# A change to a kernel

A Trainium2 kernel in raw Bass. Each change is traced through the code before it is run; then its result is given, and at the end why.

## The inputs

From the reference program:

~~~python
D_MODEL = 1024
BATCH = 1
SEQ = 1024
DEPTH = 2
DEC_BATCH = 8
DEC_SEQ = 16
PAST_LEN = 256
CHUNK = 64
QBLOCK = 128
N_GROUPS = 4
GROUP_W = D_MODEL // N_GROUPS
MIX_W = N_GROUPS * GROUP_W
EPS = 1e-6
MLA_H = 4
MLA_DN = 64
MLA_DR = 32
MLA_DV = GROUP_W // MLA_H
MLA_R = 128
ROPE_THETA = 10000.0
DIFF_H = 4
DIFF_DH = GROUP_W // (2 * DIFF_H)
SGU_H = 4
SGU_CHUNK = 128
SGU_DC = GROUP_W // SGU_H
GDN_H = 4
GDN_DK = GROUP_W // GDN_H
GDN_DV = GROUP_W // GDN_H
GDN_CONV = 4
GDN_CHUNK = 64
D_FF = 2816
FFN_CONV = 3
T5_BUCKETS = 32
T5_MAX_DIST = 128
IN_COLS = (MLA_H * (MLA_DN + MLA_DR), MLA_R, MLA_DR,
           2 * DIFF_H * DIFF_DH, 2 * DIFF_H * DIFF_DH, 2 * DIFF_H * DIFF_DH,
           GROUP_W, GROUP_W,
           3 * GROUP_W, GROUP_W, GDN_H, GDN_H)
D_IN = sum(IN_COLS)
kernel_name = 'hybrid_streaming_encoder_step'
~~~

The reference program's inputs, by name, type and shape:

~~~text
x_prompt: float32 [1, 1024, 1024]
x_sample: float32 [8, 16, 1024]
cache_mla_latent: float32 [2, 8, 256, 128]
cache_mla_krope: float32 [2, 8, 256, 32]
cache_diff_k: float32 [2, 8, 256, 4, 2, 32]
cache_diff_v: float32 [2, 8, 256, 4, 64]
state_gdn_conv: float32 [2, 8, 3, 768]
state_gdn_s: float32 [2, 8, 4, 64, 64]
state_ffn_conv: float32 [2, 8, 2, 5632]
t5_table: float32 [32, 4]
final_g: float32 [1024]
norm1_g: float32 [2, 1024]
w_in: float32 [2, 1024, 2856]
mla_lat_g: float32 [2, 128]
mla_w_uk: float32 [2, 128, 4, 64]
mla_w_uv: float32 [2, 128, 4, 64]
diff_lam_q1: float32 [2, 32]
diff_lam_k1: float32 [2, 32]
diff_lam_q2: float32 [2, 32]
diff_lam_k2: float32 [2, 32]
diff_sub_g: float32 [2, 64]
sgu_ln_g: float32 [2, 256]
sgu_ln_b: float32 [2, 256]
sgu_w: float32 [2, 4, 128, 128]
sgu_b: float32 [2, 4, 128]
gdn_conv_w: float32 [2, 4, 768]
gdn_a_log: float32 [2, 4]
gdn_dt_bias: float32 [2, 4]
gdn_norm_g: float32 [2, 64]
w_out: float32 [2, 1024, 1024]
norm2_g: float32 [2, 1024]
ffn_w_up: float32 [2, 1024, 5632]
ffn_conv_w: float32 [2, 3, 5632]
ffn_w_down: float32 [2, 2816, 1024]
~~~

## The kernel

This version passes the check below. Parts that the changes do not touch are left out, as marked.

~~~python
from contextlib import ExitStack, contextmanager
import concourse.bass as bass
from concourse import mybir
F32 = mybir.dt.float32
F32R = mybir.dt.float32r
ALU = mybir.AluOpType
ACT = mybir.ActivationFunctionType
AX_X = mybir.AxisListType.X
P = 128
DEPTH = 2
D_MODEL, SEQ, DEC_BATCH, DEC_SEQ, PAST = 1024, 1024, 8, 16, 256
SAMPLE = DEC_BATCH * DEC_SEQ
TOK = SEQ + SAMPLE
KD = D_MODEL // P
TT = TOK // P
PT_TILES = SEQ // P
NB, BLK = 3, TOK // 3
HEADS, HD = 4, 64
MLA_DN, MLA_DR, MLA_R = 64, 32, 128
D_FF = 2816
FF_TILES = D_FF // P
GDN_TAPS, FFN_TAPS = 4, 3
# ... lines 23 to 26 left out
SM = slice(SEQ, TOK)
MLA_TILES, DIFF_TILES, SGU_TILES, GDN_TILES = 6, 4, 2, 8
MLA_AT, DIFF_AT, SGU_AT, GDN_AT = 0, 6, 10, 12
IN_TILES = 20
PC = {}
# ... lines 32 to 52 left out
class Link:
    def __init__(self, eng, sem):
        self.eng, self.sem, self.n = eng, sem, 0
    def __call__(self, ins):
        self.n += 1
        ins.then_inc(self.sem, 1)
        self.eng.wait_ge(self.sem, self.n)
WSLOTS, SSLOTS, SLOT = 2, 3, 1056
EARLY = 3
DQK_W, DV_AT, GDN_W, SV_AT, SU_AT, MLA_W, OUT_W, FFN_W = 0, 4, 6, 16, 18, 20, 24, 32
MLA_ORDER = (4, 5, 2, 3)
MLA_LATE = len(MLA_ORDER)
JOIN_TILES = GDN_TILES + 2
DIFF_ORDER = (2, 3, 0, 1)
# ... lines 67 to 83 stand in the diff
        slab = 212736 // 4
        top.enter_context(nc.sbuf_tensor("slab", [P, slab], F32))
        base = nc.sbuf_base - 4 * slab
        used = {}
        def at(name, shape, byte, dtype=F32):
            used[name] = used.get(name, 0) + 1
            size = 4
            for n in shape[1:]:
                size *= n
            byte = int(byte)
            assert byte % 32 == 0 and byte + size <= 4 * slab, (name, byte, size)
            return nc.alloc_sbuf_tensor_at(name if used[name] == 1 else f"{name}_{used[name]}", shape, dtype,
                                           offset=base + byte)
        def R(rows, more=0):
            return 49152 + int(rows * ROW) // 32 * 32 + more
# ... lines 99 to 105 left out
        wf = at("w_full", [P, WSLOTS, SLOT], 15360)
        ws = at("w_split", [P, SSLOTS, 2, SLOT], 15360 + WSLOTS * SLOT * 4, F32R)
# ... lines 108 to 143 left out
        gate_keep = nc.dram_tensor("gate_keep", (P, 2, TOK), F32, kind="Internal").ap()
        qn_keep = nc.dram_tensor("qn_keep", (P, 2, TOK), F32, kind="Internal").ap()
        y_keep = nc.dram_tensor("y_keep", (P, 6, TOK), F32, kind="Internal").ap()
        kq_keep = nc.dram_tensor("kq_keep", (2, P, PT_TILES, 2, 4, P), F32, kind="Internal").ap()
# ... lines 148 to 151 left out
        PS = top.enter_context(nc.psum_tensor("PS", [P, 8, 512], F32))
        keep_names = ("w_in0", "w_in1", "w_hi", "w_lo", "x_moved", "kept_out", "out_done", "y_moved", "split_kept0", "split_kept1", "states_out",
                      "prompt_out", "bias_kept", "row_kept0", "row_kept1")
        lsem = [top.enter_context(nc.semaphore(n)) for n in keep_names]
# ... lines 156 to 159 left out
        def G(name, a=0, b=None):
            lo, hi = PC[name]
# ... lines 162 to 164 left out
        def clear(sems):
            nums = sorted(s.num for s in sems)
            starts = [n for n in nums if n - 1 not in nums]
            for lo in starts:
                hi = lo
# ... lines 170 to 174 left out
        def stage(*names, also=()):
            with ExitStack() as st:
                sems = [st.enter_context(nc.semaphore(n)) for n in names]
# ... lines 178 to 180 left out
        f_tiles, f_ups = ffn_tiles()
        W_TILES = FFN_W + len(f_tiles)
        def w_source(l, n):
# ... lines 184 to 194 left out
            if n < MLA_W:
                return d["w_in"][l, SGU_AT + n - SU_AT], KD * P
            if n < OUT_W:
# ... lines 198 to 204 stand in the diff
                return
# ... lines 206 to 226 stand in the diff
            return pe.matmul(out, w_lo, a_hi, start=False, stop=last)
        def products(pe, at_n, tiles, ready, freed, owner):
            for n in range(tiles):
                pe.wait_ge(w_lod, at_n + n + 1)
                slot = (at_n + n) % SSLOTS
# ... lines 232 to 242 left out
        def token_products(pe, at_n, w, ready, freed):
            pe.wait_ge(w_lod, at_n + 2)
            for t in range(TT):
# ... lines 246 to 248 left out
                for k in range(KD):
                    slot, i = (at_n + k // 4) % SSLOTS, k % 4
                    w_hi, w_lo = (ws[:, slot, e, i * w:(i + 1) * w] for e in range(2))
# ... lines 252 to 382 left out
        def mla_stage(l):
# ... lines 384 to 386 left out
            with stage("mla_aux", "prod_ready", "freed_a", "freed_v", "lat_sq_ready", "lat_sum", "lat_ready", "kr_ready",
# ... lines 388 to 415 left out
                def _(pe):
                    for n in range(MLA_LATE):
                        pe.wait_ge(w_lod, MLA_W + n + 1)
                        slot = (MLA_W + n) % SSLOTS
# ... lines 420 to 862 left out
            def take(self, sems):
                self.zeroed, self.s0_in, self.decay_ready = sems
# ... lines 865 to 902 left out
        def head_norm_stage(parts, div, eps, prepare=None, sums_of=None, load=None, start=None):
# ... lines 904 to 1015 left out
        def sample_view(row, taps, off, n):
            w, s0 = conv_rows(taps)
            return row[:, s0:w].rearrange("p (b j) -> p b j", b=DEC_BATCH)[:, :, off:off + n]
# ... lines 1019 to 1367 left out
        def gdn_mix_stage(l, begun):
# ... lines 1369 to 1384 left out
            W = at("NT_and_T", [P, 3, HEADS, P], R(22, 20032))
# ... lines 1386 to 1397 left out
            with stage(*names) as (block, sems):
# ... lines 1399 to 1461 left out
                def _(pe):
# ... lines 1463 to 1536 left out
                    def scan(k, i):
# ... lines 1538 to 1585 left out
                        elif i == 1:
# ... lines 1587 to 1595 left out
                            for b in range(DEC_BATCH):
                                bc = slice(16 * b, 16 * b + 16)
                                for n in range(2):
                                    col = n * 64 + 16 * (b % 4)
                                    pe.matmul(PS[:, (6, 7)[b // 4], col:col + 16], Sb[:, b, n, :],
                                              qd[:, LAG, n, bc], start=(b % 4 == 0 and n == 0), stop=False,
                                              skip_group_check=True)
# ... lines 1603 to 1621 left out
                        if i == 5:
# ... lines 1623 to 1625 left out
                            for n in range(2):
                                for c, r in ((0, 0), (1, 1), (0, 1), (1, 0)):
                                    hh = slice(n * P + 64 * r, n * P + 64 * r + 64)
                                    mm = pe.matmul(PS[halves[r], (6, 7)[c], n * 64:(n + 1) * 64], vn[halves[c], hh],
                                                   QK[halves[c], v, 2 * r + n, :], start=False, stop=True,
                                                   skip_group_check=True)
# ... lines 1632 to 1678 left out
                def _(dve):
# ... lines 1680 to 1691 left out
                    def prep(k, i):
# ... lines 1693 to 1695 left out
                        step = 64 if t < PT_TILES else 16
# ... lines 1697 to 1730 left out
                    def level(k, s):
                        L = levels(k)
# ... lines 1733 to 1786 left out
        def out_stage(l):
            units = [(n, b) for n in range(KD) for b in range(NB)]
            sq = (at("out_sq_even", [P, BLK], 13696), at("out_sq_odd", [P, BLK], R(19)))
            gain = G("norm2_g")
            with stage("prod_ready", "added", "o_high", "o_low", "sq_ready", "sq_added", "h_hi") as (
# ... lines 1792 to 1797 left out
                def _(pe):
                    for u, (n, b) in enumerate(units):
# ... lines 1800 to 1804 left out
                        slot = (OUT_W + n) % SSLOTS
# ... lines 1806 to 1846 left out
                def _(dve):
# ... lines 1848 to 1851 left out
                    for u, (n, b) in enumerate(units):
                        cols = slice(b * BLK, (b + 1) * BLK)
                        dve.wait_ge(ready, u + 1)
                        xs = x[:, n, cols]
                        dve.tensor_tensor(xs, xs, bank(n, b), ALU.add).then_inc(added, 1)
                        if 2 <= n < 2 + EARLY:
                            dve.wait_ge(hh, NB * (n - 2) + b + 1)
                            dve.scalar_tensor_tensor(out=h2[:, 1, n - 2, cols], in0=x[:, n - 2, cols],
                                                     scalar=gain[:, n - 2:n - 1], in1=h2[:, 0, n - 2, cols].bitcast(F32),
                                                     op0=ALU.mult, op1=ALU.subtract)
        def ffn_stages(l):
            pad = FFN_TAPS - 1
            W, _ = conv_rows(FFN_TAPS)
            L = W - pad
            tiles, ups = f_tiles, f_ups
            gain = G("norm2_g")
            old = at("ffn_old", [P, 2 * FF_TILES, DEC_BATCH * pad], 3104)
            new = at("ffn_new", [P, 2 * FF_TILES, (DEC_BATCH + 1) * pad], 5920)
# ... lines 1870 to 1892 stand in the diff
                    g_lo, g_hi = PC["norm1_g"]
                    sp.dma_start(gnext[:, :], d["final_g"] if final else d["par"][l + 1][:, g_lo:g_hi]).then_inc(gin, 16)
                    for n in range(FFN_W + 4, W_TILES):
                        w_load(sp, l, n)
                    for i in range(0 if final else WSLOTS):
                        sp.wait_ge(w_lod, W_TILES - WSLOTS + i + 1)
                        sp.dma_start(wf[:, i, 0:KD * P], w_source(l + 1, DQK_W + i)[0]).then_inc(nwi, 16)
                    sp.wait_ge(kept, ups)
                    sp.dma_start(d["o_fconv"][l], new[:, :, :]).then_inc(sout, 16)
                    sp.wait_ge(sout, 16)
                    sp.wait_ge(gin, 16)
                    if not final:
                        sp.wait_ge(nwi, 16 * WSLOTS)
                    for half in range(2 if final else 0):
                        ks = slice(KD // 2 * half, KD // 2 * (half + 1))
# ... lines 1908 to 1935 stand in the diff
                                        pe.wait_ge(hl, (KD - EARLY) * b + k - EARLY + 1)
                                    mm = split_product(pe, PS[:, u % 4, 0:BLK], ws[:, slot, 0, k * P:(k + 1) * P],
                                                       ws[:, slot, 1, k * P:(k + 1) * P], h2[:, 0, k, cols],
                                                       h2[:, 1, k, cols], k == 0, k == KD - 1)
                                mm.then_inc(upr, 1)
                                if c == 0:
# ... lines 1942 to 1972 stand in the diff
                @block.gpsimd
                def _(pool):
                    for b in range(NB):
                        pool.wait_ge(sqr, b + 1)
# ... lines 1977 to 2007 stand in the diff
                        xs = x[:, KD - 1, b * BLK:(b + 1) * BLK]
                        if b >= 2:
                            act.wait_ge(sqa, b - 1)
                        act.activation(sq[b % 2][:, :], xs, ACT.Square).then_inc(sqr, 1)
                        act.mul(h2[:, 0, KD - 1, b * BLK:(b + 1) * BLK], xs, gain[:, KD - 1:KD]).then_inc(hh, 1)
                    for b in range(NB):
# ... lines 2014 to 2034 stand in the diff
                                i = (KD - 1) * b + m - 1
                                if i >= 2:
                                    act.wait_ge(nsm, i - 1)
                                act.activation(sq[i % 2][:, :], x[:, m, cols], ACT.Square).then_inc(nsq, 1)
                            yield m
                    def next_root(b):
                        act.wait_ge(nrc, b + 1)
                        act.sqrt(ss[:, b, :], PS[:, SUM_BANK[b], 0:BLK]).then_inc(nrt, 1)
                    def next_high(m):
# ... lines 2044 to 2056 left out
                def _(dve):
                    link = Link(dve, lnk)
                    def lows(b):
                        cols = slice(b * BLK, (b + 1) * BLK)
                        for k in range(EARLY, KD):
                            if k == KD - 1:
                                dve.wait_ge(hh, b + 1)
                            dve.scalar_tensor_tensor(out=h2[:, 1, k, cols], in0=x[:, k, cols], scalar=gain[:, k:k + 1],
                                                     in1=h2[:, 0, k, cols].bitcast(F32), op0=ALU.mult,
                                                     op1=ALU.subtract).then_inc(hl, 1)
                    def invert(b):
                        dve.wait_ge(smr, b + 1)
# ... lines 2069 to 2076 stand in the diff
                                dve.wait_ge(rtd, b + 1)
                            if b == 0 and c >= 1:
                                dve.wait_ge(cvd, c)
                                dve.wait_ge(kept, c)
                            src = PS[:, u % 4, 0:BLK]
                            if b < 2:
                                dve.tensor_tensor(row[:, pad + b * BLK:pad + (b + 1) * BLK], src, ss[:, b, :],
                                                  ALU.mult).then_inc(upf, 1)
                            else:
                                rest = SEQ - 2 * BLK
                                dve.tensor_tensor(row[:, pad + 2 * BLK:pad + SEQ], src[:, 0:rest], ss[:, b, 0:rest], ALU.mult)
                                dve.tensor_tensor(sample_view(row, FFN_TAPS, pad, DEC_SEQ),
                                                  src[:, rest:BLK].rearrange("p (b j) -> p b j", b=DEC_BATCH),
                                                  ss[:, b, rest:BLK].rearrange("p (b j) -> p b j", b=DEC_BATCH),
                                                  ALU.mult).then_inc(upf, 1)
# ... lines 2092 to 2098 stand in the diff
                        link(dve.tensor_scalar(acc[:, 0:L], row[:, 0:L], w(0), None, ALU.mult))
                        yield True
                        for tap in range(1, FFN_TAPS):
                            for a, b in ((0, L // 2), (L // 2, L)):
                                ins = dve.scalar_tensor_tensor(out=acc[:, a:b], in0=row[:, tap + a:tap + b], scalar=w(tap),
                                                               in1=acc[:, a:b], op0=ALU.mult, op1=ALU.add)
                                if tap < FFN_TAPS - 1 and b == L:
                                    link(ins)
                                if tap < FFN_TAPS - 1 or b < L:
# ... lines 2108 to 2141 stand in the diff
                    def next_row(k):
                        if k == 0:
                            dve.wait_ge(gin, 16)
                            dve.wait_ge(nrt, 1)
                        dst = yT[:, k, 0:BLK] if final else next_rows[0][:, k, :]
                        dve.scalar_tensor_tensor(out=dst, in0=x[:, k, 0:BLK], scalar=gnext[:, k:k + 1], in1=ss[:, 0, :],
                                                 op0=ALU.mult, op1=ALU.mult).then_inc(nfull, 1)
                    lows(0)
                    lows(1)
                    invert(0)
# ... lines 2152 to 2177 stand in the diff
                        for k in range(EARLY_LOWS):
                            dve.wait_ge(nhigh, k + 1)
                            dve.tensor_tensor(h2[:, 1, k, 0:BLK], next_rows[0][:, k, :],
                                              h2[:, 0, k, 0:BLK].bitcast(F32), ALU.subtract)
        def samples_stage(l, lat_s):
            qrs = at("q_rope", [96, DEC_BATCH, HEADS, DEC_SEQ], R(18))
# ... lines 2184 to 2640 left out
def layouts(a):
# ... lines 2642 to 2646 left out
    def tiled(w):
        L, K, N = w.shape
# ... lines 2649 to 2655 left out
    cols = [q[..., 0:64].reshape(DEPTH, D_MODEL, 256), q[..., 64:96].reshape(DEPTH, D_MODEL, P),
            swapped(q[..., 64:96]).reshape(DEPTH, D_MODEL, P), w[:, :, 384:512], kr, swapped(kr), zero,
            w[:, :, 544:800], w[:, :, 800:1056], w[:, :, 1312:1568], w[:, :, 1824:2592], w[:, :, 2592:2848]]
# ... lines 2659 to 2795 left out
~~~

## The check

Each version is built for the chip and then run in the instruction-level simulator with its race detector on. The run must end, and the outputs must be finite and agree with the reference within bounds. A version can fail by a data race, a semaphore race, a deadlock, NaN or inf, wrong values, a read of memory that it has not written, or a refusal by the build. The simulator fills memory that was never written with NaN and refuses most reads of bytes that still belong to an earlier tile.

## Change 1, to the kernel above

~~~diff
--- before.py
+++ after.py
@@ -67,17 +67,18 @@
 ROW = TOK * 4
 def ffn_tiles():
     parts = FF_TILES // 2
-    tiles, ups = [], 0
-    for q in range(parts + 1):
-        downs = [("down", q - 1, 2 * q - 2), ("down", q - 1, 2 * q - 1)] if q >= 1 else []
-        for i in range(4 if q < parts else 0):
-            if i == 3 and q < parts - 1:
-                tiles += downs
-            tiles.append(("up", ups, (i % 2) * FF_TILES + 2 * q + i // 2))
-            ups += 1
-        if q >= parts - 1:
-            tiles += downs
-    return tiles, ups
+    tiles = []
+    for q in range(parts):
+        mixes = [("mix", q - 1, h) for h in range(2)] if q >= 1 else []
+        for i in range(4):
+            tiles.append(("up", 4 * q + i, (i % 2) * FF_TILES + 2 * q + i // 2))
+            if mixes and i in (1, 2):
+                tiles.append(mixes[i - 1])
+    last = parts - 1
+    tiles = [t for t in tiles if t[0] != "mix" or t[1] < last - 1]
+    tiles += [("mix", last - 1, h) for h in range(2)]
+    tiles += [("down", last, 2 * last + e) for e in range(2)]
+    return tiles, 4 * parts
 def build(nc, d):
     top = ExitStack()
     with top:
@@ -198,7 +199,9 @@
                 return d["w_in"][l, MLA_AT + MLA_ORDER[n - MLA_W]], KD * P
             if n < FFN_W:
                 return d["w_out"][l, n - OUT_W], KD * P
-            kind, _, t = f_tiles[n - FFN_W]
+            kind, q, t = f_tiles[n - FFN_W]
+            if kind == "mix":
+                return d["w_down"][l, 2 * q:2 * q + 2, :, 512 * t:512 * t + 512].rearrange("e p c -> p e c"), KD * P
             return (d["w_up"] if kind == "up" else d["w_down"])[l, t], KD * P
         def w_load(sp, l, n):
             if n >= W_TILES:
@@ -206,21 +209,26 @@
             if n >= WSLOTS:
                 sp.wait_ge(w_lod, n - WSLOTS + 1)
             src, w = w_source(l, n)
-            sp.dma_start(wf[:, n % WSLOTS, 0:w], src).then_inc(w_loaded[n % WSLOTS], 16)
+            dst = wf[:, n % WSLOTS, 0:w]
+            if n >= FFN_W and f_tiles[n - FFN_W][0] == "mix":
+                dst = dst.rearrange("p (e c) -> p e c", e=2)
+            sp.dma_start(dst, src).then_inc(w_loaded[n % WSLOTS], 16)
+        def slot_of(n):
+            return n % SSLOTS if n < FFN_W else 2 * ((n - FFN_W + 1) % 2)
         def w_high(act, n, l=0):
             if n >= W_TILES:
                 return
             w = w_source(l, n)[1]
             if n >= WSLOTS:
                 act.wait_ge(w_loaded[n % WSLOTS], 16 * (n // WSLOTS))
-            act.copy(ws[:, n % SSLOTS, 0, 0:w], wf[:, n % WSLOTS, 0:w]).then_inc(w_hid, 1)
+            act.copy(ws[:, slot_of(n), 0, 0:w], wf[:, n % WSLOTS, 0:w]).then_inc(w_hid, 1)
         def w_low(pool, n, l=0):
             if n >= W_TILES:
                 return
             w = w_source(l, n)[1]
             pool.wait_ge(w_hid, n + 1)
-            pool.tensor_tensor(ws[:, n % SSLOTS, 1, 0:w], wf[:, n % WSLOTS, 0:w],
-                               ws[:, n % SSLOTS, 0, 0:w].bitcast(F32), ALU.subtract).then_inc(w_lod, 1)
+            pool.tensor_tensor(ws[:, slot_of(n), 1, 0:w], wf[:, n % WSLOTS, 0:w],
+                               ws[:, slot_of(n), 0, 0:w].bitcast(F32), ALU.subtract).then_inc(w_lod, 1)
         def split_product(pe, out, w_hi, w_lo, a_hi, a_lo, first, last):
             pe.matmul(out, w_hi, a_hi, start=first, stop=False)
             pe.matmul(out, w_hi, a_lo, start=False, stop=False)
@@ -1870,23 +1878,60 @@
             row = at("ffn_row", [P, W], R(24))
             ag = at("ffn_gate", [P, W], R(24, 4704))
             au = at("ffn_up", [P, W], R(24, 9408))
-            a2 = at("ffn_act", [P, 2, 2, 2, TOK], R(24, 14112), F32R)
+            HALF = TOK // 2
+            a7 = at("ffn_act_mixed", [P, 2, 7, HALF], R(24, 14112), F32R)
+            a7f = at("ffn_act_sums", [P, 7, HALF], R(24, 14112 + 7 * HALF * 4))
+            a2 = at("ffn_act", [P, 2, 2, TOK], R(20), F32R)
+            mix_w = [(at("mix_high", [P, 7, 256], 34816, F32R), at("mix_low", [P, 7, 256], 41984, F32R),
+                      at("mix_sums", [P, 7, 256], 41984)),
+                     (at("mix_last_high", [P, 7, 256], R(8), F32R), at("mix_last_low", [P, 7, 256], R(8, 7168), F32R),
+                      at("mix_last_sums", [P, 7, 256], R(8, 7168)))]
+            kept_sum = (at("kept_sum0", [P, HALF], R(24, 46368)), at("kept_sum1", [P, HALF], R(24, 48672)),
+                        at("kept_sum2", [P, HALF], 32256))
             sq = (at("ffn_sq_even", [P, BLK], 13696), at("ffn_sq_odd", [P, BLK], R(24, 50976)))
             with stage("aux_in", "up_ready", "up_freed", "down_ready", "added",
                        "pads_ready", "conv_done", "silu_done", "act_full", "act_hi", "act_lo", "state_kept",
                        "state_out", "ffn_link", "h_hi", "h_lo", "sq_ready", "sq_added", "sum_ready", "recip_done",
                        "root_done", "gain_in", "next_w_in", "next_sq", "next_sum", "next_ready", "next_recip",
-                       "next_root", "next_full", "next_high", also=lsem) as (
+                       "next_root", "next_full", "next_high", "w_summed", "w_sum_link", "act_summed", "sum_kept",
+                       "sum_added", also=lsem) as (
                     block, (aux, upr, upf, dnr, added, pads, cvd, sld, afl, ahi, alo, kept, sout, lnk, hh, hl, sqr, sqa,
-                            smr, rcd, rtd, gin, nwi, nsq, nsm, nrd, nrc, nrt, nfull, nhigh)):
+                            smr, rcd, rtd, gin, nwi, nsq, nsm, nrd, nrc, nrt, nfull, nhigh, wsm, wsl, asm, skp, sad)):
                 LAST = FF_TILES // 2 - 1
                 final = l + 1 == DEPTH
                 SUM_BANK = (0, 3)
+                A11, A12, A22, S1, S2, S3, S4 = range(7)
+                B11, T1, B21, B22, T3, T2, T4 = range(7)
+                MIXED = {"m1": (A11, B11), "m2": (A12, B21), "m3": (S4, B22), "m4": (A22, T4), "m5": (S1, T1),
+                         "m6": (S2, T2), "m7": (S3, T3)}
+                STEPS = (("m1", 0, 0), ("m5", 0, 1), ("m1", 1, 2), ("m6", 0, 0), ("m3", 0, 1), ("m6", 1, 2), ("m7", 0, 0),
+                         ("m2", 0, 1), ("m7", 1, 2), ("m4", 0, 0), ("m5", 1, 1), ("m4", 1, 2), ("m2", 1, 0), ("m3", 1, 1))
+                SUM_STEPS = (1, 3, 4, 6)
+                ADD_STEPS = (2, 5, 7, 8, 9, 10, 11, 12, 13, 14)
+                M_STEPS, M_ADDS, M_SUMS = len(STEPS), len(ADD_STEPS), len(SUM_STEPS)
+                BANKS = (4, 6, 2)
+                MIXES = 2 * LAST
+                DN0, AD0 = M_STEPS * MIXES, M_ADDS * MIXES
+                def mixed_out(s):
+                    return PS[:, BANKS[s]:BANKS[s] + 2, 0:HALF // 2]
+                def halves(ap):
+                    return ap.rearrange("p (j c) -> p j c", j=2)
+                def x_part(h, p, i, j):
+                    return x[:, 4 * h + 2 * i + p, HALF * j:HALF * (j + 1)]
+                def mix_weights(n):
+                    return mix_w[int(tiles[n][1] == LAST - 1 and tiles[n][2] == 1)]
                 def down_unit(u):
-                    c, i = divmod(u, KD * NB)
-                    if c == LAST:
-                        return i % KD, i // KD
-                    return i // NB, i % NB
+                    return u % KD, u // KD
+                def slot_free(eng, n):
+                    if n < 2:
+                        return
+                    kind, c, t = tiles[n - 2]
+                    if kind == "up":
+                        eng.wait_ge(upr, NB * (c + 1))
+                    else:
+                        eng.wait_ge(dnr, M_STEPS * (2 * c + t + 1))
+                    if mix_weights(n) is mix_w[1] if tiles[n][0] == "mix" else tiles[n][0] == "down":
+                        eng.wait_ge(upr, NB * ups)
                 @block.sync
                 def _(sp):
                     sp.dma_start(old[:, :, :], d["c_fconv"][l]).then_inc(aux, 16)
@@ -1908,28 +1953,46 @@
                         sp.wait_ge(nfull, KD // 2 * (half + 1))
                         sp.dma_start(d["o_y"][:, ks, 0:BLK], yT[:, ks, 0:BLK]).then_inc(y_out, 16)
                 def hi(act, n):
-                    if n >= len(tiles):
+                    slot_free(act, n)
+                    if tiles[n][0] != "mix":
+                        w_high(act, FFN_W + n)
                         return
-                    if n >= SSLOTS:
-                        kind, c, _ = tiles[n - SSLOTS]
-                        if kind == "up":
-                            act.wait_ge(upr, NB * (c + 1))
-                        else:
-                            act.wait_ge(dnr, KD * NB * (c + 1))
-                    w_high(act, FFN_W + n)
+                    w, raw = mix_weights(n), wf[:, (FFN_W + n) % WSLOTS, 0:KD * P].rearrange("p (i c) -> p i c", c=256)
+                    act.wait_ge(wsm, 2 * tiles[n][1] + tiles[n][2] + 1)
+                    act.copy(w[0][:, A11], raw[:, 0])
+                    act.copy(w[0][:, A12:A22 + 1], raw[:, 2:4])
+                    act.copy(w[0][:, S1:S4 + 1], w[2][:, S1:S4 + 1]).then_inc(w_hid, 1)
+                def weight_sums(pool, link, n):
+                    slot_free(pool, n)
+                    pool.wait_ge(w_loaded[(FFN_W + n) % WSLOTS], 16 * ((FFN_W + n) // WSLOTS))
+                    w, raw = mix_weights(n)[2], wf[:, (FFN_W + n) % WSLOTS, 0:KD * P].rearrange("p (i c) -> p i c", c=256)
+                    link(pool.tensor_tensor(w[:, S1], raw[:, 1], raw[:, 3], ALU.add))
+                    pool.tensor_tensor(w[:, S3], raw[:, 0], raw[:, 1], ALU.subtract)
+                    link(pool.tensor_tensor(w[:, S2], w[:, S1], raw[:, 0], ALU.subtract))
+                    pool.tensor_tensor(w[:, S4], raw[:, 2], w[:, S2], ALU.subtract).then_inc(wsm, 1)
                 def lo(pool, n):
-                    if n < len(tiles) - 1:
+                    if tiles[n][0] != "mix":
                         w_low(pool, FFN_W + n)
+                        return
+                    w, raw = mix_weights(n), wf[:, (FFN_W + n) % WSLOTS, 0:KD * P].rearrange("p (i c) -> p i c", c=256)
+                    pool.wait_ge(w_hid, FFN_W + n + 1)
+                    pool.tensor_tensor(w[1][:, A11], raw[:, 0], w[0][:, A11].bitcast(F32), ALU.subtract)
+                    pool.tensor_tensor(w[1][:, A12:A22 + 1], raw[:, 2:4], w[0][:, A12:A22 + 1].bitcast(F32), ALU.subtract)
+                    pool.tensor_tensor(w[1][:, S1:S4 + 1], w[2][:, S1:S4 + 1], w[0][:, S1:S4 + 1].bitcast(F32),
+                                       ALU.subtract).then_inc(w_lod, 1)
                 @block.tensor
                 def _(pe):
-                    for n, (kind, c, _) in enumerate(tiles):
+                    for n, (kind, c, t) in enumerate(tiles):
                         if kind == "up":
                             pe.wait_ge(w_lod, FFN_W + n + 1)
-                            slot = (FFN_W + n) % SSLOTS
+                            slot = slot_of(FFN_W + n)
+                            after = 2 * tiles[n - 1][1] + tiles[n - 1][2] if tiles[n - 1][0] == "mix" else None
                             for b in range(NB):
                                 u = c * NB + b
                                 if u >= 4:
                                     pe.wait_ge(upf, u - 3)
+                                if after is not None and u % 4 in (2, 3):
+                                    pe.wait_ge(added, M_ADDS * after + 8)
                                 cols = slice(b * BLK, (b + 1) * BLK)
                                 for k in range(KD):
                                     if c == 0 and k >= EARLY:
@@ -1942,31 +2005,60 @@
                                     pe.wait_ge(sqa, b + 1)
                                     pe.matmul(PS[:, 4 + b, 0:BLK], ones[:, :], ss[:, b, :], start=True,
                                               stop=True).then_inc(smr, 1)
-                        elif tiles[n - 1][0] == "down" and tiles[n - 1][1] == c:
+                        elif kind == "mix":
+                            k = 2 * c + t
+                            w = mix_weights(n)
+                            pe.wait_ge(w_lod, FFN_W + n + 1)
+                            pe.wait_ge(alo, 2 * (c + 1))
+                            units = NB * (1 + max(m[1] for m in tiles[:n] if m[0] == "up"))
+                            for i, (name, p, s) in enumerate(STEPS):
+                                if i == 2:
+                                    pe.wait_ge(upf, 1 + max(u for u in range(units) if u % 4 in (2, 3)))
+                                if i < 3 and k >= 1:
+                                    pe.wait_ge(added, M_ADDS * (k - 1) + (9, 10, 8)[i])
+                                if name == "m6":
+                                    pe.wait_ge(skp, M_SUMS * k + 1 + p)
+                                elif name == "m7":
+                                    pe.wait_ge(skp, M_SUMS * k + 3 + p)
+                                elif i >= 3:
+                                    last_use = max(j for j in range(i) if STEPS[j][2] == s)
+                                    pe.wait_ge(added, M_ADDS * k + ADD_STEPS.index(last_use + 1) + 1)
+                                a, b = MIXED[name]
+                                fresh = name in ("m1", "m2", "m5")
+                                for j in range(2):
+                                    out = PS[:, BANKS[s] + j, 0:HALF // 2]
+                                    cols = slice(HALF // 2 * j, HALF // 2 * (j + 1))
+                                    w_hi, w_lo = (w[e][:, a, p * P:(p + 1) * P] for e in range(2))
+                                    pe.matmul(out, w_hi, a7[:, 0, b, cols], start=fresh, stop=False, skip_group_check=True)
+                                    pe.matmul(out, w_hi, a7[:, 1, b, cols], start=False, stop=False, skip_group_check=True)
+                                    mm = pe.matmul(out, w_lo, a7[:, 0, b, cols], start=False, stop=True,
+                                                   skip_group_check=True)
+                                mm.then_inc(dnr, 1)
+                        elif tiles[n - 1][0] == "down":
                             def half_unit(u, e):
                                 m, b = down_unit(u)
                                 cols = slice(b * BLK, (b + 1) * BLK)
-                                slot = (FFN_W + n - 1 + e) % SSLOTS
+                                slot = slot_of(FFN_W + n - 1 + e)
                                 return split_product(pe, PS[:, 4 + u % 4, 0:BLK], ws[:, slot, 0, m * P:(m + 1) * P],
-                                                     ws[:, slot, 1, m * P:(m + 1) * P], a2[:, c % 2, 0, e, cols],
-                                                     a2[:, c % 2, 1, e, cols], e == 0, e == 1)
-                            first = c * KD * NB
-                            ahead = 4 if c == LAST else 0
-                            pe.wait_ge(w_lod, FFN_W + n + (0 if ahead else 1))
-                            pe.wait_ge(alo, 2 * (c + 1))
-                            for u in range(first, first + ahead):
-                                pe.wait_ge(added, u - 3)
+                                                     ws[:, slot, 1, m * P:(m + 1) * P], a2[:, 0, e, cols],
+                                                     a2[:, 1, e, cols], e == 0, e == 1)
+                            def bank_free(u):
+                                pe.wait_ge(added, AD0 + (u - 3 if u >= 4 else u // 2 - 1))
+                            ahead = 4
+                            pe.wait_ge(w_lod, FFN_W + n)
+                            pe.wait_ge(alo, 2 * LAST + 1)
+                            for u in range(ahead):
+                                bank_free(u)
                                 half_unit(u, 0)
-                            if ahead:
-                                pe.wait_ge(w_lod, FFN_W + n + 1)
-                            for u in range(first, first + KD * NB):
+                            pe.wait_ge(w_lod, FFN_W + n + 1)
+                            pe.wait_ge(alo, 2 * LAST + 2)
+                            for u in range(KD * NB):
                                 m, b = down_unit(u)
-                                if u >= first + ahead:
-                                    if u >= 4:
-                                        pe.wait_ge(added, u - 3)
+                                if u >= ahead:
+                                    bank_free(u)
                                     half_unit(u, 0)
                                 half_unit(u, 1).then_inc(dnr, 1)
-                                if c == LAST and b >= 1 and m == 3:
+                                if b >= 1 and m == 3:
                                     pe.wait_ge(nsm, (KD - 1) * b)
                                     pe.matmul(PS[:, SUM_BANK[b - 1], 0:BLK], ones[:, :], ss[:, b - 1, :], start=True,
                                               stop=True).then_inc(nrd, 1)
@@ -1977,31 +2069,69 @@
                         pool.tensor_tensor(ss[:, b, :], ss[:, b, :], sq[b % 2][:, :], ALU.add).then_inc(sqa, 1)
                     pool.memset(row[:, 0:pad], 0.0)
                     pool.wait_ge(aux, 16)
+                    link = Link(pool, wsl)
+                    def add_sums(q, h):
+                        k = 2 * q + h
+                        for i in range(M_SUMS):
+                            p, j = i % 2, i // 2
+                            pool.wait_ge(skp, M_SUMS * k + i + 1)
+                            if i == 2:
+                                pool.wait_ge(added, M_ADDS * k + 2)
+                            xs = x_part(h, p, 0, j)
+                            pool.tensor_tensor(xs, xs, kept_sum[(M_SUMS * k + i) % 3][:, :], ALU.add).then_inc(sad, 1)
                     for n, (kind, c, t) in enumerate(tiles):
+                        behind = tiles[n + 1:n + 2] if n >= 1 and kind != "down" else []
+                        for next_kind, *_ in behind:
+                            if next_kind == "mix":
+                                weight_sums(pool, link, n + 1)
+                        if kind == "mix":
+                            add_sums(c, t)
+                        for _ in behind:
+                            lo(pool, n + 1)
                         if kind == "up":
                             if c >= 1:
                                 pool.wait_ge(cvd, c)
                             pool.tensor_copy(sample_view(row, FFN_TAPS, 0, pad),
                                              old[:, t, :].rearrange("p (b j) -> p b j", j=pad)).then_inc(pads, 1)
-                        lo(pool, n + 2)
-                        if kind == "up":
                             pool.wait_ge(upf, (c + 1) * NB)
                             pool.tensor_copy(new[:, t, 0:pad], row[:, SEQ:SEQ + pad])
                             pool.tensor_copy(new[:, t, pad:].rearrange("p (b j) -> p b j", j=pad),
                                              sample_view(row, FFN_TAPS, DEC_SEQ, pad)).then_inc(kept, 1)
+                    lo(pool, len(tiles) - 1)
                     for i in range((KD - 1) * NB):
                         b = i // (KD - 1)
                         pool.wait_ge(nsq, i + 1)
                         pool.wait_ge(nsm, i)
                         pool.tensor_tensor(ss[:, b, :], ss[:, b, :], sq[i % 2][:, :], ALU.add).then_inc(nsm, 1)
-                def act_high(act, j):
-                    q, e = j // 2, j % 2
-                    act.wait_ge(afl, j + 1)
-                    if q >= 2:
-                        act.wait_ge(dnr, KD * NB * (q - 1))
-                    act.copy(a2[:, q % 2, 0, e, 0:SEQ], au[:, 0:SEQ])
-                    act.copy(a2[:, q % 2, 0, e, SM].rearrange("p (b i) -> p b i", b=DEC_BATCH),
-                             sample_view(au, FFN_TAPS, 0, DEC_SEQ)).then_inc(ahi, 1)
+                def highs_early(act, q):
+                    act.wait_ge(afl, 2 * q + 1)
+                    if q >= 1:
+                        act.wait_ge(dnr, 2 * M_STEPS * q)
+                    act.copy(a7[:, 0, B11], au[:, 0:HALF])
+                    act.copy(a7f[:, T3], au[:, HALF:TOK]).then_inc(ahi, 1)
+                    act.wait_ge(asm, 2 * q + 1)
+                    act.copy(a7[:, 0, T1], a7f[:, T1])
+                    act.copy(a7f[:, T2], a7f[:, T1]).then_inc(ahi, 1)
+                def highs_late(act, q):
+                    act.wait_ge(afl, 2 * q + 2)
+                    act.copy(a7[:, 0, B21:B22 + 1], halves(au[:, 0:TOK])).then_inc(ahi, 1)
+                    act.wait_ge(asm, 2 * q + 2)
+                    act.copy(a7[:, 0, T3:T4 + 1], a7f[:, T3:T4 + 1]).then_inc(ahi, 1)
+                def highs_plain(act, e):
+                    act.wait_ge(afl, 2 * LAST + e + 1)
+                    act.wait_ge(upr, NB * ups)
+                    act.copy(a2[:, 0, e, :], au[:, 0:TOK]).then_inc(ahi, 1)
+                def gate(act, j):
+                    act.wait_ge(cvd, 2 * j + 1)
+                    act.activation(ag[:, 0:L], ag[:, 0:L], ACT.Silu).then_inc(sld, 1)
+                def keep_sums(act, q, h):
+                    k = 2 * q + h
+                    for i, step in enumerate(SUM_STEPS):
+                        n = M_SUMS * k + i
+                        act.wait_ge(dnr, M_STEPS * k + step)
+                        if n >= 3:
+                            act.wait_ge(sad, n - 2)
+                        act.copy(halves(kept_sum[n % 3][:, :]), mixed_out(STEPS[step - 1][2])).then_inc(skp, 1)
                 @block.scalar
                 def _(act):
                     for b in range(NB):
@@ -2014,21 +2144,29 @@
                         act.wait_ge(rcd, b + 1)
                         act.sqrt(ss[:, b, :], PS[:, 4 + b, 0:BLK]).then_inc(rtd, 1)
                     for n, (kind, c, t) in enumerate(tiles):
-                        if kind == "down":
-                            hi(act, n + 2)
-                            if tiles[n - 1][0] == "up" and tiles[n - 1][1] % 2 == 1:
-                                act_high(act, tiles[n - 1][1] // 2)
-                            continue
-                        hi(act, n + 2)
-                        if c % 2 == 1:
-                            act.wait_ge(cvd, c)
-                            act.activation(ag[:, 0:L], ag[:, 0:L], ACT.Silu).then_inc(sld, 1)
-                        elif c >= 1 and tiles[n - 1][0] == "up":
-                            act_high(act, c // 2 - 1)
+                        ending = kind == "mix" and c == LAST - 1
+                        if ending and t == 0:
+                            highs_plain(act, 0)
+                        elif 1 <= n < len(tiles) - 2:
+                            hi(act, n + 1)
+                        if kind == "mix":
+                            keep_sums(act, c, t)
+                        if ending:
+                            hi(act, n + 1 if t == 0 else n + 2)
+                            if t == 0:
+                                highs_plain(act, 1)
+                        if kind == "up":
+                            q, j = divmod(c, 4)
+                            if j == 0 and q >= 1:
+                                highs_late(act, q - 1)
+                            if j == 3 and q < LAST:
+                                highs_early(act, q)
+                            if j % 2 == 1:
+                                gate(act, c // 2)
                     def next_squares(b):
                         cols = slice(b * BLK, (b + 1) * BLK)
                         for m in range(KD):
-                            act.wait_ge(added, (LAST * NB + b) * KD + m + 1)
+                            act.wait_ge(added, AD0 + b * KD + m + 1)
                             if m == 0:
                                 act.activation(ss[:, b, :], x[:, 0, cols], ACT.Square)
                             else:
@@ -2069,8 +2207,8 @@
                         s = PS[:, 4 + b, 0:BLK]
                         link(dve.tensor_scalar(s, s, 1.0 / D_MODEL, EPS, ALU.mult, ALU.add))
                         dve.reciprocal(s, s).then_inc(rcd, 1)
-                    def take(c):
-                        for b in range(NB):
+                    def take(c, blocks=range(NB)):
+                        for b in blocks:
                             u = c * NB + b
                             dve.wait_ge(upr, u + 1)
                             if c == 0:
@@ -2092,7 +2230,9 @@
                     def convolve(c, t):
                         dve.wait_ge(upf, (c + 1) * NB)
                         dve.wait_ge(pads, c + 1)
-                        if c >= 2:
+                        if c % 2 == 0:
+                            dve.wait_ge(afl, c // 2)
+                        else:
                             dve.wait_ge(alo, c // 2)
                         acc = (ag, au)[c % 2]
                         w = lambda j: G("ffn_conv", t * FFN_TAPS + j, t * FFN_TAPS + j + 1)
@@ -2108,34 +2248,56 @@
                                     yield True
                         ins.then_inc(cvd, 1)
                         yield True
-                        if c % 2 == 1:
-                            j = c // 2
-                            q, e = j // 2, j % 2
-                            dve.wait_ge(cvd, c + 1)
-                            dve.wait_ge(sld, j + 1)
-                            dve.tensor_tensor(au[:, 0:L], ag[:, 0:L], au[:, 0:L], ALU.mult).then_inc(afl, 1)
-                            yield True
-                            yield True
-                            yield True
-                            dve.wait_ge(ahi, j + 1)
-                            a_hi = a2[:, q % 2, 0, e, :].bitcast(F32)
-                            dve.tensor_tensor(a2[:, q % 2, 1, e, 0:SEQ], au[:, 0:SEQ], a_hi[:, 0:SEQ], ALU.subtract)
-                            dve.tensor_tensor(a2[:, q % 2, 1, e, SM].rearrange("p (b i) -> p b i", b=DEC_BATCH),
-                                              sample_view(au, FFN_TAPS, 0, DEC_SEQ),
-                                              a_hi[:, SM].rearrange("p (b i) -> p b i", b=DEC_BATCH),
-                                              ALU.subtract).then_inc(alo, 1)
+                    def product(j):
+                        dve.wait_ge(cvd, 2 * j + 2)
+                        dve.wait_ge(sld, j + 1)
+                        dve.tensor_tensor(au[:, 0:SEQ], ag[:, 0:SEQ], au[:, 0:SEQ], ALU.mult)
+                        dve.tensor_tensor(au[:, SM].rearrange("p (b i) -> p b i", b=DEC_BATCH),
+                                          sample_view(ag, FFN_TAPS, 0, DEC_SEQ), sample_view(au, FFN_TAPS, 0, DEC_SEQ),
+                                          ALU.mult).then_inc(afl, 1)
+                    def sums_early(q):
+                        dve.wait_ge(afl, 2 * q + 1)
+                        if q >= 1:
+                            dve.wait_ge(dnr, 2 * M_STEPS * q)
+                        dve.tensor_tensor(a7f[:, T1], au[:, HALF:TOK], au[:, 0:HALF], ALU.subtract).then_inc(asm, 1)
+                    def lows_early(q):
+                        dve.wait_ge(ahi, 4 * q + 2)
+                        dve.tensor_tensor(a7[:, 1, B11], au[:, 0:HALF], a7[:, 0, B11].bitcast(F32), ALU.subtract)
+                        dve.tensor_tensor(a7[:, 1, T1], a7f[:, T1], a7[:, 0, T1].bitcast(F32), ALU.subtract).then_inc(alo, 1)
+                    def sums_late(q):
+                        dve.wait_ge(afl, 2 * q + 2)
+                        dve.wait_ge(ahi, 4 * q + 2)
+                        dve.tensor_tensor(a7f[:, T3], au[:, HALF:TOK], a7f[:, T3], ALU.subtract)
+                        link(dve.tensor_tensor(a7f[:, T2], au[:, HALF:TOK], a7f[:, T2], ALU.subtract))
+                        dve.tensor_tensor(a7f[:, T4], au[:, 0:HALF], a7f[:, T2], ALU.subtract).then_inc(asm, 1)
+                    def lows_late(q):
+                        dve.wait_ge(ahi, 4 * q + 4)
+                        dve.tensor_tensor(a7[:, 1, B21:B22 + 1], halves(au[:, 0:TOK]), a7[:, 0, B21:B22 + 1].bitcast(F32),
+                                          ALU.subtract)
+                        dve.tensor_tensor(a7[:, 1, T3:T4 + 1], a7f[:, T3:T4 + 1], a7[:, 0, T3:T4 + 1].bitcast(F32),
+                                          ALU.subtract).then_inc(alo, 1)
+                    def low_plain(e):
+                        dve.wait_ge(ahi, 4 * LAST + e + 1)
+                        dve.tensor_tensor(a2[:, 1, e, :], au[:, 0:TOK], a2[:, 0, e, :].bitcast(F32),
+                                          ALU.subtract).then_inc(alo, 1)
+                    ADD_TO = {"m5": (1, 1), "m3": (0, 1), "m7": (1, 1), "m2": (0, 0), "m4": (1, 0)}
+                    def mix_adds(q, h, between=iter(())):
+                        k = 2 * q + h
+                        for step in ADD_STEPS:
+                            name, p, s = STEPS[step - 1]
+                            dve.wait_ge(dnr, M_STEPS * k + step)
+                            if name == "m2":
+                                dve.wait_ge(sad, M_SUMS * k + 1 + p)
+                            elif name == "m3" and p == 1:
+                                dve.wait_ge(sad, M_SUMS * k + 4)
+                            xs = halves(x_part(h, p, *ADD_TO[name]))
+                            dve.tensor_tensor(xs, xs, mixed_out(s), ALU.add).then_inc(added, 1)
+                            next(between, None)
                     def add(u):
                         m, b = down_unit(u)
-                        dve.wait_ge(dnr, u + 1)
+                        dve.wait_ge(dnr, DN0 + u + 1)
                         xs = x[:, m, b * BLK:(b + 1) * BLK]
                         dve.tensor_tensor(xs, xs, PS[:, 4 + u % 4, 0:BLK], ALU.add).then_inc(added, 1)
-                    def last_low():
-                        n = W_TILES - 1
-                        w = KD * P
-                        dve.wait_ge(w_lod, n)
-                        dve.wait_ge(w_hid, n + 1)
-                        dve.tensor_tensor(ws[:, n % SSLOTS, 1, 0:w], wf[:, n % WSLOTS, 0:w],
-                                          ws[:, n % SSLOTS, 0, 0:w].bitcast(F32), ALU.subtract).then_inc(w_lod, 1)
                     def invert_next(b):
                         dve.wait_ge(nrd, b + 1)
                         invert_sums(dve, link, PS[:, SUM_BANK[b], 0:BLK]).then_inc(nrc, 1)
@@ -2152,26 +2314,57 @@
                     lows(2)
                     invert(1)
                     invert(2)
-                    conv = iter(())
-                    for n, (kind, c, t) in enumerate(tiles):
-                        if kind == "up":
+                    def convolve_tile(c):
+                        for _ in convolve(c, tiles[[t[:2] for t in tiles].index(("up", c))][2]):
+                            pass
+                    for q in range(LAST + 1):
+                        c = 4 * q
+                        if q == 0:
                             take(c)
-                            conv = convolve(c, t)
-                            if tiles[n + 1][0] == "up":
-                                for _ in conv:
-                                    pass
-                        elif tiles[n - 1][0] == "down" and tiles[n - 1][1] == c:
-                            for u in range(c * KD * NB, (c + 1) * KD * NB):
-                                if u == LAST * KD * NB:
-                                    last_low()
-                                next(conv, None)
-                                add(u)
-                                m, b = down_unit(u)
-                                if c == LAST and b == 1 and m == 5:
-                                    invert_next(0)
-                                if c == LAST and b == 2:
-                                    next_row(m)
-                            assert next(conv, None) is None
+                        else:
+                            convolve_tile(c - 1)
+                            product(2 * q - 1)
+                            sums_late(q - 1)
+                            take(c, range(NB - 1))
+                            lows_late(q - 1)
+                            take(c, range(NB - 1, NB))
+                        convolve_tile(c)
+                        take(c + 1)
+                        if 1 <= q < LAST:
+                            mix_adds(q - 1, 0)
+                        convolve_tile(c + 1)
+                        product(2 * q)
+                        take(c + 2)
+                        if 1 <= q < LAST:
+                            mix_adds(q - 1, 1)
+                        if q < LAST:
+                            sums_early(q)
+                        convolve_tile(c + 2)
+                        if q < LAST:
+                            lows_early(q)
+                        take(c + 3)
+                    def ending():
+                        low_plain(0)
+                        yield True
+                        yield from convolve(ups - 1, tiles[[t[:2] for t in tiles].index(("up", ups - 1))][2])
+                        product(2 * LAST + 1)
+                        yield True
+                        yield True
+                        yield True
+                        yield True
+                        low_plain(1)
+                        yield True
+                    left = ending()
+                    for h in range(2):
+                        mix_adds(LAST - 1, h, left)
+                    assert next(left, None) is None
+                    for u in range(KD * NB):
+                        add(u)
+                        m, b = down_unit(u)
+                        if b == 1 and m == 5:
+                            invert_next(0)
+                        if b == 2:
+                            next_row(m)
                     if final:
                         invert_next(1)
                     else:
~~~

### Trace

1. Hunks in order.
   - `ffn_tiles` now emits "up", "mix" and "down".
   - `w_source`/`w_load` fetch a mix tile as two 512-column pieces. From `FFN_W` on, `slot_of` uses ws slots 2 and 0 only.
   - New buffers: `a7`, `a7f`, a smaller `a2` at R(20), `mix_w`, `kept_sum`. Five new semaphores.
   - `hi`, `weight_sums` and `lo` split weights. PE runs 14 steps per mix on banks (4,5), (6,7), (2,3).
   - Pool gets `add_sums`, Act gets `keep_sums`, `highs_*` and `gate`, DVE gets `product`, `sums_*`, `lows_*`, `mix_adds` and `ending`. `last_low` goes.

2. Tile list. parts=11, LAST=10, ups=44. Indices 0-3 are up0-3. Then come up4, up5, mix(0,0) at 6, up6 at 7, mix(0,1) at 8, up7 at 9. The end is 58-61 up40-43, 62-63 mix 9, 64-65 down. That makes 66 tiles and W_TILES=98. The old list was 44+22, also 98, so the next layer's raw slot parity holds.

3. Bytes. ws slots start at 23808, 32256 and 40704, and end at 49152. `kept_sum2` is 32256-34560. `mix_high` is 34816-41984, so it enters slot 2; `mix_low` is 41984-49152. Does a live tile sit there? In-loop mixes have even index, where `slot_of` gives 2, and `slot_free` waits for tile n-2, the previous slot-2 user. Tile 63 is odd but uses R(8). Tile 64 returns to slot 2 after `dnr` >= 266, the end of mix 62. Above R(24)=159744, `a7` ends at +46368, the kept sums at +50976 and `sq` odd at +52512, giving 212256 <= 212736. Offsets divide by 32.

4. R(8) and R(20). The out stage's scratch at R(19) and the row count fit h2 at R(8)-R(24), though its declaration is left out. If so, the new buffers overwrite h2. Writers: `weight_sums(63)` and `hi(63)` pass `eng.wait_ge(upr, NB * ups)`, and `highs_plain` waits for the same 132. All up matmuls have finished by then. The low half of `a2` follows `ahi`.

5. Algebra. raw[0..3] are A11, A21, A12, A22. S1=A21+A22, S2=S1-A11, S3=A11-A21, S4=A12-S2. T1=B12-B11, T3=B22-B12, T2=B22-T1, T4=B21-T2 (sign flipped, so m4 is added).
   - C11=P1+P2: kept sum j=0 plus m2 to (0,0).
   - C12=P1+P6+P5+P3: kept sum j=1 plus m5+m3 to (0,1).
   - C22=(P1+P6+P7)+P5: m7 and m5 to (1,1).
   - C21=P1+P6+P7+P4: the continued bank to (1,0).
   Every output is complete, for p=0 and p=1.

6. PSUM reuse in one mix. Step 4 waits `skp` 4k+1, step 6 waits 4k+2, steps 7 and 9 wait 4k+3 and 4k+4. Step 5 waits added 10k+1, step 8 10k+2, step 10 10k+3, then 4, 5, 6, 7 for steps 11-14. Each is the add that read that bank pair. The next mix waits 9, 10, 8 for its three pairs. Does start=False add rather than overwrite? The Trainium skill's PSUM page says bits stay set until the next first_mm in that bank; m1, m5 and m2 open each chain, reads change no bits, and no up unit is issued inside a mix. Banks 2,3 are taken after `upf` for the last such unit and given back after added 10k+8, since step 12's add is the eighth.

7. x shared by Pool and DVE. C11: DVE m2 waits sad 4k+1+p. C12 p=0: DVE adds step 5, then Pool i=2 waits added 10k+2. C12 p=1: DVE step 14 waits sad 4k+4. Kept buffer n%3 is rewritten after sad n-2, exactly when n-3 was consumed. No unordered pair remains.

8. Activations. `convolve` even waits afl c/2, so the product has read ag. Odd waits alo c//2: alo rises once per product (early, late, plain), so au is free. Act's B12 copy into T3 precedes ahi 4q+2, which `lows_early` waits for. `sums_early` and `highs_early` wait dnr 28q, the end of mixes q-1. `a7f` aliases the low half: Act reads T1, then DVE overwrites it after ahi 4q+2; T3..T4 likewise after 4q+4. `link` orders T2 before T4.

9. In-place sample product. It reads au at 1026+18b+i and writes 1024+16b+i. The write index is always below every later read. fp32 tensor_tensor has no two-port mode, per the VectorE page, so the halves are not run in parallel. The first product covers only 0:1024.

10. Weight path. Pool writes sums after `slot_free` and `w_loaded`; Act waits `wsm`, copies and raises `w_hid`; Pool subtracts and raises `w_lod`. S1 and S2 are linked before their readers. Sums occupy indices 3-6 while low A values use 0-2. The next raw DMA waits for `w_lod`.

11. Deadlock, middle trip (q=1). Pool at n=5 does sums(6), Act hi(6), Pool lo(6), then pads for up5. PE mix 6 needs upf through up5; DVE takes up5 before `mix_adds(0,0)`. Act at n=6 does hi(7), needing upr 18, then keeps sums; Pool adds; lo(7) follows. Up6 needs added 8, reached in those adds. Mix 8 needs take(6), placed before `mix_adds(0,1)`. highs_early(1) needs product(2), whose gate(2) ran at n=5. No cycle.

12. Deadlock, end. Act: hi(62), gate(21), highs_plain(0), keep(9,0), hi(63), highs_plain(1), hi(64), keep(9,1), hi(65). DVE's generator: call 1 low_plain(0) (ahi 41), calls 2-6 convolve(43) (alo 21), call 7 product(21), call 11 low_plain(1), which follows the first add of mix 63. product(21) falls inside mix 62's ten adds, so highs_plain(1) can end. Eleven yields fit in 20 calls, so the assertion holds. hi(64) needs only mix 62 done. Pool then does lo(64) and finally lo(65), replacing `last_low`.

13. Downs. AD0=200. u=0,1 wait 199, u=2,3 wait 200, u=4 waits 201. Slots are 2 and 0. Bank 3's sum matmul comes after added 198. `next_squares` uses AD0+8b+m+1, matching `down_unit`. The location of `next_rows` is left out; nothing is concluded from it.

14. Weighing. No fault was found on the printed lines. The riskiest new access is the reuse of h2 bytes by `mix_last` and `a2`, closed by `eng.wait_ge(upr, NB * ups)` and its Act twin. Residual risk lies in unseen placements and accuracy of the seven-product form. The forecast is a pass.

Verdict before the run: it passes the check (chance of passing: 86 in 100).

### Result

The version failed with a data race.

~~~text
RaceCondition: Single-core race (core 0)
READ(x_58) without proper synchronization with prior op WRITE(x_58) which is DVE instruction #1096, but this READ is only synchronized with DVE instructions through #1095.
Prior Instruction I-17835 : DVE TensorTensor wait:S[down_ready]>=9 out=[dt.float32@x_58_set+4032:[[9216, 128], [1, 576]]] in=[dt.float32@x_58_set+4032:[[9216, 128], [1, 576]], dt.float32@PS_set+1024:[[4096, 128], [512, 2], [1, 288]]] op=AluOpType.add  update:S[added]++1
Current Instruction I-17839 : DVE TensorTensor wait:S[down_ready]>=11 out=[dt.float32@x_58_set+4032:[[9216, 128], [1, 576]]] in=[dt.float32@x_58_set+4032:[[9216, 128], [1, 576]], dt.float32@PS_set+3072:[[4096, 128], [512, 2], [1, 288]]] op=AluOpType.add  update:S[added]++1
~~~

## Trying a fix

The message names two DVE adds into x+4032, that is tile 3, columns 576 on. I-17835 waits down_ready 9: m7, p=1, banks 2 and 3. I-17839 waits 11: m5, p=1, banks 6 and 7. `ADD_TO` sends both to (1, 1), and only step 10 stands between them. Before step 11 PE waits only for step 8's add, the last use of its bank pair, which is #1095; #1096 is step 9's. The change's `STEPS` and `ADD_TO` set this off: queue order does not cover the read after the write. The p=0 pair, steps 2 and 7, is ordered through PE's wait before step 5. A repair must order step 9's add, the fifth `added` of the mix, before step 11's. DVE waiting on `added` does that without holding PE back.

~~~diff
--- before.py
+++ after.py
@@ -2289,4 +2289,6 @@
                             if name == "m2":
                                 dve.wait_ge(sad, M_SUMS * k + 1 + p)
+                            elif name == "m5" and p == 1:
+                                dve.wait_ge(added, M_ADDS * k + ADD_STEPS.index(9) + 1)
                             elif name == "m3" and p == 1:
                                 dve.wait_ge(sad, M_SUMS * k + 4)
~~~

Step 9 has index 4 in `ADD_STEPS`, so the wait is for 10k+5, raised by an add already issued; it cannot deadlock and adds no bytes or semaphores. Every other repeated x target is ordered through PE's waits, `sad` or Pool's wait on `added`. The failure came in mix 0, so later mixes, `ending`, the reuse of h2 bytes and the accuracy of seven products have not yet been exercised. Recounting these found no fault, but left-out placements keep some risk. Chance of passing: 83 in 100.

The patched version passed the check.

The run confirms the added wait: the message is gone and the outputs agree with the reference, though the patched version was not run on a chip. It cures the fault at the one place that lacks the edge, m5 at p=1. It gives up only that step 11's add may start before step 9's has finished; step 10's may still be in flight. Nothing of the change is undone.

## Why change 1 failed

The rule comes from the message: a DVE read of bytes that an earlier DVE instruction wrote needs a semaphore wait that covers that write, direct or through another engine, or an explicit drain between the two.

Before the change each `add(u)` wrote its x block once per chunk, and the wait on `added` that freed its PSUM bank also reached the previous chunk's add to that block.

On a chip (not run), step 10's add stands between the two. The Trainium skill's VectorE page measured that one intervening DVE op removes the stale read, so likely only the checker objects. The page also says DRAIN gives no read-after-write safety.

The trace in hindsight. Step 7 went wrong. It closed with "No unordered pair remains" after examining only DVE against Pool and the reuse of the kept buffers. Two adds on DVE into the same x slice were never paired.

The printed code showed the fault. Step 5 of the trace itself lists "m7 and m5 to (1,1)". Grouping `ADD_STEPS` by p and `ADD_TO` gives just two repeated targets within a mix, one for each p. Step 6 had correctly computed that PE step 11 waits for `added` 10k+4. Set against the fifth increment, which is step 9's, that number is one short. Step 6 used it only for PSUM reuse, where it does suffice.

The tile, slot and generator counts in steps 2, 3 and 12 recount correctly, and the patched version passed with them unchanged.

To carry over. When a DVE instruction reads bytes that an earlier DVE instruction wrote, as adds that accumulate in place do, list every such pair and check that the later one's waits, direct or through another engine, or an explicit drain between the two, cover the earlier write; waits that free the PSUM source bank may cover a different add.
